# A change to a kernel

A Trainium2 kernel in Tile. Each change is traced through the code before it is run; then its result is given, and at the end why.

## The inputs

From the reference program:

~~~python
D_MODEL = 1024
BATCH = 1
SEQ = 512
DEPTH = 2
CHUNK = 64
Q_BLOCK = 128
D_MIX = D_MODEL
SSD_WIDTH = D_MIX // 2
SSD_HEAD_DIM = 64
SSD_HEADS = SSD_WIDTH // SSD_HEAD_DIM
SSD_GROUPS = 2
SSD_HPG = SSD_HEADS // SSD_GROUPS
SSD_STATE = 128
SSD_CONV = 4
SSD_CONV_DIM = SSD_WIDTH + 2 * SSD_GROUPS * SSD_STATE
SSD_IN = SSD_WIDTH + SSD_CONV_DIM + SSD_HEADS
FOX_WIDTH = D_MIX // 4
FOX_HEAD_DIM = 64
FOX_HEADS = FOX_WIDTH // FOX_HEAD_DIM
FOX_IN = 3 * FOX_WIDTH + FOX_HEADS
SCONV_WIDTH = D_MIX - SSD_WIDTH - FOX_WIDTH
SCONV_K = 3
SCONV_IN = 3 * SCONV_WIDTH
D_IN_PROJ = SSD_IN + FOX_IN + SCONV_IN
D_FF = 2816
ALPHA = (2 * DEPTH) ** 0.25
BETA = (8 * DEPTH) ** -0.25
LN_EPS = 1e-5
RMS_EPS = 1e-5
N_SUB = 3
kernel_name = "hybrid_ssd_fox_shortconv_macaron_deepnorm_adaln"
_first_inputs = setup_inputs
_narrow_inputs = setup_inputs
~~~

The reference program's inputs, by name, type and shape:

~~~text
x: float32 [1, 512, 1024]
c: float32 [1, 1024]
ln_in_g: float32 [1024]
ln_in_b: float32 [1024]
ada_w: float32 [2, 1024, 9216]
ada_b: float32 [2, 9216]
ffn1_w_in: float32 [2, 1024, 5632]
ffn1_w_out: float32 [2, 2816, 1024]
mix_w_in: float32 [2, 1024, 3084]
mix_w_out: float32 [2, 1024, 1024]
ssd_conv_w: float32 [2, 4, 1024]
ssd_conv_b: float32 [2, 1024]
ssd_dt_bias: float32 [2, 8]
ssd_a_log: float32 [2, 8]
ssd_d: float32 [2, 8]
ssd_norm_g: float32 [2, 512]
fox_f_bias: float32 [2, 4]
sconv_w: float32 [2, 3, 256]
ffn2_w_in: float32 [2, 1024, 5632]
ffn2_w_out: float32 [2, 2816, 1024]
ln_g: float32 [2, 3, 1024]
ln_b: float32 [2, 3, 1024]
~~~

## The kernel

This version passes the check below.

~~~python
from contextlib import ExitStack
import concourse.bass as bass
import concourse.tile as tile
from concourse import mybir
from concourse._compat import with_exitstack
from concourse.masks import make_identity
F32 = mybir.dt.float32
F32R = mybir.dt.float32r
BF16 = mybir.dt.bfloat16
AF = mybir.ActivationFunctionType
ALU = mybir.AluOpType
AX = mybir.AxisListType
P = 128
D = 1024
T = 512
NT = T // P
KD = D // P
DFF = 2816
NPAIR = DFF // 256
DEPTH = 2
ALPHA = (2 * DEPTH) ** 0.25
LN_EPS = 1e-5
RMS_EPS = 1e-5
NEG = -1.0e30
NLONG = 30
NTMP = 7
NW = 6
WSZ = 1072
C_Z, C_XS, C_B, C_C, C_DT = 0, 512, 1024, 1280, 1536
C_Q, C_K, C_V, C_F = 1544, 1800, 2056, 2312
C_SB, C_SC, C_SX = 2316, 2572, 2828
@with_exitstack
def trunk(ctx, tc, x, c, ln_in_g, ln_in_b, ada_w, ada_b, ffn1_w_in, ffn1_w_out,
          mix_w_in, mix_w_out, ssd_conv_w, ssd_conv_b, ssd_dt_bias, ssd_a_log,
          ssd_d, ssd_norm_g, fox_f_bias, sconv_w, ffn2_w_in, ffn2_w_out,
          ln_g, ln_b, out):
    nc = tc.nc
    pe, dve, act, pool, sp = nc.tensor, nc.vector, nc.scalar, nc.gpsimd, nc.sync
    const = ctx.enter_context(tc.tile_pool(name="const", bufs=1))
    rawp = ctx.enter_context(tc.tile_pool(name="rawp", bufs=2))
    adap = ctx.enter_context(tc.tile_pool(name="adap", bufs=2))
    whp = ctx.enter_context(tc.tile_pool(name="whp", bufs=NW))
    wlp = ctx.enter_context(tc.tile_pool(name="wlp", bufs=NW))
    lp = ctx.enter_context(tc.tile_pool(name="lp", bufs=NLONG))
    tp = ctx.enter_context(tc.tile_pool(name="tp", bufs=NTMP))
    hp = ctx.enter_context(tc.tile_pool(name="hp", bufs=1))
    sm = ctx.enter_context(tc.tile_pool(name="sm", bufs=4))
    psa = ctx.enter_context(tc.tile_pool(name="psa", bufs=4, space=bass.MemoryType.PSUM))
    psb = ctx.enter_context(tc.tile_pool(name="psb", bufs=4, space=bass.MemoryType.PSUM))
    def pa(shape, name):
        return psa.tile(shape, F32, tag="a", name=name)
    def pb(shape, name):
        return psb.tile(shape, F32, tag="b", name=name)
    def slot(shape, dt, name):
        return lp.tile(shape, dt, tag="s", name=name)
    def tmp(shape, name, dt=F32):
        return tp.tile(shape, dt, tag="t", name=name)
    def mm3(ps, lh, ll, rh, rl, first, last):
        pe.matmul(ps, ll, rh, start=first, stop=False)
        pe.matmul(ps, lh, rl, start=False, stop=False)
        pe.matmul(ps, lh, rh, start=False, stop=last)
    ident = const.tile([P, P], F32, name="ident")
    make_identity(nc, ident)
    identb = const.tile([P, P], BF16, name="identb")
    dve.tensor_copy(identb, ident)
    ones = const.tile([P, P], F32, name="ones")
    pool.memset(ones, 1.0)
    upper = const.tile([P, P], F32, name="upper")
    pool.affine_select(upper, ones, pattern=[[1, P]], compare_op=ALU.is_ge, fill=0.0,
                       base=0, channel_multiplier=-1)
    slowr = const.tile([P, P], F32R, name="slowr")
    slow = const.tile([P, P], F32, name="slow")
    pool.affine_select(slow, ones, pattern=[[-1, P]], compare_op=ALU.is_gt, fill=0.0,
                       base=0, channel_multiplier=1)
    dve.tensor_copy(slowr, slow)
    negm = tmp([P, P], "negm")
    pool.memset(negm, 0.0)
    negmb = const.tile([P, P], BF16, name="negmb")
    pool.affine_select(negm, negm, pattern=[[-1, P]], compare_op=ALU.is_ge, fill=NEG,
                       base=0, channel_multiplier=1)
    dve.tensor_copy(negmb, negm)
    selr = const.tile([4, 4, P], F32R, name="selr")
    dve.tensor_copy(selr, ident[0:4, 0:4].unsqueeze(2).to_broadcast([4, 4, P]))
    mhalf = const.tile([P, 2], F32, name="mhalf")
    pool.memset(mhalf, -0.5)
    sgn12 = const.tile([P, 12], F32, name="sgn12")
    pool.memset(sgn12[:, 0:4], -1.0)
    pool.memset(sgn12[:, 4:12], 1.0)
    cT = const.tile([P, KD], F32, name="cT")
    sp.dma_start(cT, c.rearrange("o (p k) -> p (o k)", k=KD))
    act.activation(cT, cT, AF.Silu)
    xt = [const.tile([P, D], F32, name=f"x{t}") for t in range(NT)]
    def load_x(t):
        sp.dma_start(xt[t], x[0, t * P:(t + 1) * P, :])
    R_CW, R_CB, R_SW, NROW = 72, 104, 112, 118
    vT = [const.tile([P, NROW], F32, name=f"vT{l}") for l in range(DEPTH)]
    lnT = const.tile([P, 112], F32, name="lnT")
    def rows_v(l):
        rows = slot([NROW, P], F32, f"rows{l}")
        act.dma_start(rows[0:72, :], ada_b[l].rearrange("(r p) -> r p", p=P))
        act.dma_start(rows[R_CW:R_CB, :], ssd_conv_w[l].rearrange("k (c p) -> (k c) p", p=P))
        act.dma_start(rows[R_CB:R_SW, :], ssd_conv_b[l].rearrange("(c p) -> c p", p=P))
        act.dma_start(rows[R_SW:NROW, :], sconv_w[l].rearrange("k (c p) -> (k c) p", p=P))
        ps = pb([P, NROW], f"pvt{l}")
        pe.transpose(ps, rows, ident[0:NROW, 0:NROW])
        dve.tensor_copy(vT[l], ps)
    def rows_ln():
        rows = slot([112, P], F32, "rowsl")
        act.dma_start(rows[0:8, :], ln_in_g.rearrange("(r p) -> r p", p=P))
        act.dma_start(rows[8:16, :], ln_in_b.rearrange("(r p) -> r p", p=P))
        act.dma_start(rows[16:64, :], ln_g.rearrange("l j (r p) -> (l j r) p", p=P))
        act.dma_start(rows[64:112, :], ln_b.rearrange("l j (r p) -> (l j r) p", p=P))
        ps = pb([P, 112], "plnt")
        pe.transpose(ps, rows, ident[0:112, 0:112])
        dve.tensor_copy(lnT, ps)
    bias12, na12, dbc = [], [], []
    def small_loads(l):
        b = const.tile([P, 12], F32, name=f"bias12{l}")
        act.dma_start(b[:, 0:4], fox_f_bias[l].partition_broadcast(P))
        act.dma_start(b[:, 4:12], ssd_dt_bias[l].partition_broadcast(P))
        bias12.append(b)
        na = const.tile([P, 12], F32, name=f"na12{l}")
        act.dma_start(na[:, 4:12], ssd_a_log[l].partition_broadcast(P))
        act.activation(na[:, 4:12], na[:, 4:12], AF.Exp)
        dve.tensor_scalar(na[:, 4:12], na[:, 4:12], -1.0, None, op0=ALU.mult)
        pool.memset(na[:, 0:4], -1.0)
        na12.append(na)
        d = const.tile([P, 8], F32, name=f"dbc{l}")
        act.dma_start(d, ssd_d[l].partition_broadcast(P))
        dbc.append(d)
    gates = {}
    aff = {}
    modA = [None] * 7
    modB = [None] * 7
    def ada_acc(l, col):
        w = ada_w[l].rearrange("(p k) f -> p k f", k=KD)
        acc = [slot([P, 512], F32, f"acc{l}_{col}_{h}") for h in range(2)]
        for k in range(KD):
            raw = adap.tile([P, D], F32, tag="ra", name=f"ra{l}_{col}_{k}")
            sp.dma_start(raw, w[:, k, col:col + D])
            for h in range(2):
                rk = raw[:, h * 512:(h + 1) * 512]
                if k == 0:
                    dve.tensor_scalar(acc[h], rk, cT[:, 0:1], None, op0=ALU.mult)
                else:
                    dve.scalar_tensor_tensor(acc[h], rk, cT[:, k:k + 1], acc[h],
                                             op0=ALU.mult, op1=ALU.add)
            yield acc
    def new_mod(s):
        modA[s] = const.tile([P, KD], F32, name=f"modA{s}")
        modB[s] = const.tile([P, KD], F32, name=f"modB{s}")
    def mod_finish(s, a, b, psc, pss):
        l, j = divmod(s, 3)
        g0, b0 = (0, 8) if s == 0 else (8 + 8 * s, 56 + 8 * s)
        r = j * 24
        sc, sh = modA[s][:, a:b], modB[s][:, a:b]
        mt = sm.tile([P, KD], F32, tag="mtmp", name="mtmp")[:, a:b]
        dve.scalar_tensor_tensor(sc, psc, 1.0, vT[l][:, r + 8 + a:r + 8 + b], op0=ALU.add, op1=ALU.add)
        dve.tensor_tensor(sh, pss, vT[l][:, r + a:r + b], ALU.add)
        dve.tensor_tensor(mt, sc, lnT[:, b0 + a:b0 + b], ALU.mult)
        dve.tensor_tensor(sh, sh, mt, ALU.add)
        dve.tensor_tensor(sc, sc, lnT[:, g0 + a:g0 + b], ALU.mult)
    def ada_ss(s):
        l, j = divmod(s, 3)
        new_mod(s)
        pres = []
        for which in (1, 0):
            acc = None
            for acc in ada_acc(l, (j * 3 + which) * D):
                yield
            ps = pb([P, KD], f"pm{s}_{which}")
            for k in range(KD):
                pe.matmul(ps[:, k:k + 1], acc[k // 4][:, (k % 4) * P:(k % 4 + 1) * P], ones[:, 0:1],
                          start=True, stop=True)
            if which == 1:
                sc = sm.tile([P, KD], F32, tag="sc", name="sc", bufs=2)
                dve.tensor_copy(sc, ps)
                ps = sc
            pres.append(ps)
        mod_finish(s, 0, KD, *pres)
    def ada_first(h):
        w = ada_w[0].rearrange("(p k) f -> p k f", k=KD)
        raws = []
        for which, pl, tag in ((1, whp, "wh"), (0, wlp, "wl")):
            c0 = which * D + h * 512
            if h == 0:
                for u in range(4):
                    raw = pl.tile([P, 2, 512], F32, tag=tag, name=f"rf{h}_{which}_{u}")
                    sp.dma_start(raw, w[:, 2 * u:2 * u + 2, c0:c0 + 512])
                    raws += [raw[:, 0, :], raw[:, 1, :]]
            else:
                for k in range(KD):
                    raw = slot([P, 512], F32, f"rf{h}_{which}_{k}")
                    sp.dma_start(raw, w[:, k, c0:c0 + 512])
                    raws.append(raw)
        return raws
    def ada_first_sum(h, raws):
        pres = []
        for which in (1, 0):
            r = raws[(1 - which) * KD:(2 - which) * KD]
            acc = tmp([P, 512], f"af{h}_{which}")
            dve.tensor_scalar(acc, r[0], cT[:, 0:1], None, op0=ALU.mult)
            for k in range(1, KD):
                dve.scalar_tensor_tensor(acc, r[k], cT[:, k:k + 1], acc, op0=ALU.mult, op1=ALU.add)
            ps = pb([P, 4], f"pmf{h}_{which}")
            for k in range(4):
                pe.matmul(ps[:, k:k + 1], acc[:, k * P:(k + 1) * P], ones[:, 0:1], start=True, stop=True)
            if which == 1:
                sc = sm.tile([P, KD], F32, tag="sc", name="sc", bufs=2)
                dve.tensor_copy(sc[:, 0:4], ps)
                ps = sc[:, 0:4]
            pres.append(ps)
        mod_finish(0, h * 4, h * 4 + 4, *pres)
    def ada_gate(s):
        l, j = divmod(s, 3)
        col = (j * 3 + 2) * D
        gate = [slot([P, 512], F32, f"gate{s}_{h}") for h in range(2)]
        for h in range(2):
            sp.dma_start(gate[h], ada_b[l, col + h * 512:col + h * 512 + 512].partition_broadcast(P))
        acc = None
        for acc in ada_acc(l, col):
            yield
        for h in range(2):
            ps = pb([P, 512], f"pg{s}_{h}")
            pe.matmul(ps, ones, acc[h], start=True, stop=True)
            dve.tensor_tensor(gate[h], ps, gate[h], ALU.add)
        gates[s] = gate
    def ln_vectors(s):
        g, b = (ln_in_g, ln_in_b) if s == 0 else (ln_g[(s - 1) // 3, (s - 1) % 3], ln_b[(s - 1) // 3, (s - 1) % 3])
        for n, v in (("g", g), ("b", b)):
            for h in range(2):
                a = slot([P, 512], F32, f"ln{n}{s}_{h}")
                act.dma_start(a, v[h * 512:(h + 1) * 512].partition_broadcast(P))
                aff[s, n, h] = a
    pending = []
    def tick(n=1):
        while pending and n:
            try:
                next(pending[0])
                n -= 1
            except StopIteration:
                pending.pop(0)
    def drain():
        while pending:
            tick()
    def load(w, c0, r0, k, n, name):
        raw = rawp.tile([P, 2048], F32, tag="raw", name="r" + name)
        v = raw[:, :k * n].rearrange("p (k f) -> p k f", f=n)
        sp.dma_start(v, w[r0:r0 + k * P, c0:c0 + n].rearrange("(k p) f -> p k f", p=P))
        return v
    def split(v, name):
        a, b = v.shape[1], v.shape[2]
        wh = whp.tile([P, WSZ], F32R, tag="wh", name="h" + name)[:, :a * b].rearrange("p (a b) -> p a b", b=b)
        wl = wlp.tile([P, WSZ], F32R, tag="wl", name="l" + name)[:, :a * b].rearrange("p (a b) -> p a b", b=b)
        act.activation(wh, v, AF.Copy)
        dve.tensor_tensor(wl, v, wh.bitcast(F32), ALU.subtract)
        return wh, wl
    def cols_unit(w, c0, name):
        v = load(w, c0, 0, KD, 256, name)
        return [split(v[:, :, j * P:(j + 1) * P], f"{name}_{j}") for j in range(2)]
    def rows_unit(w, r0, c0, nk, name):
        v = load(w, c0, r0, nk, 512, name)
        return [split(v[:, 2 * j:2 * j + 2, :], f"{name}_{j}") for j in range(nk // 2)]
    hT = [None, None]
    def new_hT(s):
        hT[0] = hp.tile([P, KD, T], F32R, tag="hh", name=f"hh{s}")
        hT[1] = hp.tile([P, KD, T], F32R, tag="hl", name=f"hl{s}")
    def ln_stat(t, h, st):
        dve.bn_stats(st[:, h, :], xt[t][:, h * 512:(h + 1) * 512])
    def new_st(t):
        return sm.tile([P, 2, 6], F32, tag=f"st{t}", name=f"st{t}", bufs=1)
    def ln_mr(st):
        mv = sm.tile([P, 2], F32, tag="mv", name="mv")
        dve.bn_aggr(mv, st)
        ve = sm.tile([P, 1], F32, tag="ve", name="ve")
        dve.tensor_scalar(ve, mv[:, 1:2], LN_EPS, None, op0=ALU.add)
        rs = sm.tile([P, 1], F32, tag="rs", name="rs")
        pool.tensor_tensor(rs, ve, mhalf[:, 0:1], ALU.pow)
        return mv[:, 0:1], rs
    def finish(t, st):
        mu, rs = ln_mr(st)
        for h in range(2):
            hs = slice(h * 512, (h + 1) * 512)
            xh = xt[t][:, hs]
            dve.scalar_tensor_tensor(xh, xh, mu, aff[6, "g", h], op0=ALU.subtract, op1=ALU.mult)
            dve.scalar_tensor_tensor(xh, xh, rs, aff[6, "b", h], op0=ALU.mult, op1=ALU.add)
            sp.dma_start(out[0, t * P:(t + 1) * P, hs], xh)
    def ln_norm(t, st):
        mu, rs = ln_mr(st)
        dve.tensor_scalar(xt[t], xt[t], mu, rs, op0=ALU.subtract, op1=ALU.mult)
    def modulate(s, t, qq=(0, 1)):
        ts = slice(t * P, (t + 1) * P)
        for q in qq:
            qs = slice(q * 4, q * 4 + 4)
            ps = pb([P, 4, P], f"ptr{s}_{t}_{q}")
            for k in range(4):
                kk = q * 4 + k
                pe.transpose(ps[:, k, :], xt[t][:, kk * P:(kk + 1) * P], ident)
            hf = tmp([P, 4, P], f"hf{s}_{t}_{q}")
            for k in range(4):
                kk = q * 4 + k
                act.activation(hf[:, k, :], ps[:, k, :], AF.Identity,
                               scale=modA[s][:, kk:kk + 1], bias=modB[s][:, kk:kk + 1])
            act.activation(hT[0][:, qs, ts], hf, AF.Copy)
            dve.tensor_tensor(hT[1][:, qs, ts], hf, hT[0][:, qs, ts].bitcast(F32), ALU.subtract)
    def x_affine(s, eng):
        ln_vectors(s)
        for t in range(NT):
            for h in range(2):
                xh = xt[t][:, h * 512:(h + 1) * 512]
                eng.tensor_tensor(xh, xh, aff[s, "g", h], ALU.mult)
                eng.tensor_tensor(xh, xh, aff[s, "b", h], ALU.add)
    def fold(s, ps, t, h, first, half):
        hs = slice(h * 512, (h + 1) * 512)
        gy = tmp([P, 512], "gy")
        if half:
            dve.scalar_tensor_tensor(gy, ps, 0.5, gates[s][h], op0=ALU.mult, op1=ALU.mult)
        else:
            dve.tensor_tensor(gy, ps, gates[s][h], ALU.mult)
        if first:
            dve.scalar_tensor_tensor(xt[t][:, hs], xt[t][:, hs], ALPHA, gy,
                                     op0=ALU.mult, op1=ALU.add)
        else:
            dve.tensor_tensor(xt[t][:, hs], xt[t][:, hs], gy, ALU.add)
    def by_token(ah, al):
        return lambda t: (ah[:, t * P:(t + 1) * P], al[:, t * P:(t + 1) * P])
    def ffn(s, w_in, w_out):
        for gi, grp in enumerate((range(0, 6), range(6, NPAIR))):
            acts = []
            for jp in grp:
                units, banks = [], []
                for which in range(2):
                    if s == 0 and jp == 0:
                        units.append(first_units[which])
                    else:
                        units.append(cols_unit(w_in, which * DFF + jp * 256, f"i{s}_{jp}_{which}"))
                    banks.append([pa([P, T], f"pf{s}_{jp}_{which}_{j}") for j in range(2)])
                    tick(2)
                for (ka, kb) in ((0, 4), (4, 8)) if s == 0 and jp == 0 else ((0, 8),):
                    for (a, b) in ((0, 256), (256, 512)) if jp == 0 and s > 0 else ((0, 512),):
                        for j in range(2):
                            for which in range(2):
                                wh, wl = units[which][j]
                                for k in range(ka, kb):
                                    mm3(banks[which][j][:, a:b], wh[:, k, :], wl[:, k, :],
                                        hT[0][:, k, a:b], hT[1][:, k, a:b], k == 0, k == KD - 1)
                for j in range(2):
                    sg = tmp([P, T], "sg")
                    act.activation(sg, banks[0][j], AF.Silu)
                    af = tmp([P, T], "af")
                    dve.tensor_tensor(af, sg, banks[1][j], ALU.mult)
                    ah = slot([P, T], F32R, f"ah{s}_{jp}_{j}")
                    al = slot([P, T], F32R, f"al{s}_{jp}_{j}")
                    act.activation(ah, af, AF.Copy)
                    dve.tensor_tensor(al, af, ah.bitcast(F32), ALU.subtract)
                    acts.append(by_token(ah, al))
                if jp == 1:
                    x_affine(s, pool)
                    if s == 0:
                        rows_v(1)
                        small_loads(0)
                        small_loads(1)
            last = gi == 1
            if last:
                drain()
                if s == 5:
                    ln_vectors(6)
            out_proj(s, w_out, grp[0] * 256, acts, True, not last, last)
    def out_proj(s, w_out, r0, acts, half, first, last):
        n = len(acts)
        st = [new_st(t) for t in range(NT)] if last else None
        if last and s < 5:
            new_hT(s + 1)
        for h in range(2):
            ws = []
            for a in range(0, n, 4):
                for wh, wl in rows_unit(w_out, r0 + a * P, h * 512, min(4, n - a), f"o{s}_{r0}_{h}_{a}"):
                    ws += [(wh[:, k, :], wl[:, k, :]) for k in range(2)]
            banks = [(pa, pb)[h]([P, 512], f"po{s}_{r0}_{h}_{t}") for t in range(NT)]
            def go(ks, t):
                for k in ks:
                    mm3(banks[t], *acts[k](t), *ws[k], k == 0, k == n - 1)
            nhead = n if not (last and h == 1) else max(0, n - 10)
            for k in range(nhead):
                for t in range(NT):
                    go((k,), t)
            for t in range(NT):
                go(range(nhead, n), t)
                fold(s, banks[t], t, h, first, half)
                if last:
                    ln_stat(t, h, st[t])
                if last and h == 1:
                    if s == 5:
                        finish(t, st[t])
                        continue
                    ln_norm(t, st[t])
                    if t > 0:
                        modulate(s + 1, t - 1)
            if last and h == 1 and s < 5:
                modulate(s + 1, NT - 1)
    def mixer(s, l):
        w_in, w_out = mix_w_in[l], mix_w_out[l]
        def feat(c0, name, epi, halves=False):
            us = cols_unit(w_in, c0, name)
            banks = [pa([P, T], f"pj{name}_{j}") for j in range(2)]
            for (a, b) in (((0, 256), (256, 512)) if halves else ((0, 512),)):
                for j in range(2):
                    wh, wl = us[j]
                    for k in range(KD):
                        mm3(banks[j][:, a:b], wh[:, k, :], wl[:, k, :],
                            hT[0][:, k, a:b], hT[1][:, k, a:b], k == 0, k == KD - 1)
            for j in range(2):
                epi(j, banks[j])
        v_l = vT[l]
        def conv_silu(ci, dst):
            def epi(j, ps):
                cc = ci + j
                w = lambda k: v_l[:, R_CW + k * 8 + cc:R_CW + k * 8 + cc + 1]
                acc = slot([P, T], F32, f"cv{s}_{cc}")
                act.activation(acc, ps, AF.Identity, scale=w(3), bias=v_l[:, R_CB + cc:R_CB + cc + 1])
                for sh in (1, 2, 3):
                    dve.scalar_tensor_tensor(acc[:, sh:], ps[:, :T - sh], w(3 - sh), acc[:, sh:],
                                             op0=ALU.mult, op1=ALU.add)
                silus.append(act.activation(acc, acc, AF.Silu))
                dst[cc] = acc
            return epi
        xbc = {}
        silus = []
        v0 = sm.tile([P, NT, 12], F32, tag="v0", name="v0", bufs=1)
        us = []
        for u in range(2):
            raw = rawp.tile([P, 2048], F32, tag="raw", name=f"rm{s}v{u}")
            v = raw[:, 0:4 * 268].rearrange("p (k f) -> p k f", f=268)
            rs = slice(u * 512, (u + 1) * 512)
            sp.dma_start(v[:, :, 0:260], w_in[rs, C_V:C_V + 260].rearrange("(k p) f -> p k f", p=P))
            sp.dma_start(v[:, :, 260:268], w_in[rs, C_DT:C_DT + 8].rearrange("(k p) f -> p k f", p=P))
            us.append(split(v, f"m{s}v{u}"))
        vv = []
        for t in range(NT):
            ts = slice(t * P, (t + 1) * P)
            ps = pa([P, 268], f"pv{s}_{t}")
            for k in range(KD):
                wh, wl = us[k // 4]
                mm3(ps, hT[0][:, k, ts], hT[1][:, k, ts], wh[:, k % 4, :], wl[:, k % 4, :],
                    k == 0, k == KD - 1)
            dve.tensor_tensor(v0[:, t, :], ps[:, 256:268], bias12[l], ALU.add)
            if t % 2 == 0:
                vv.append(slot([P, 2, 256], F32, f"v{s}_{t}"))
            act.activation(vv[-1][:, t % 2, :], ps[:, 0:256], AF.Copy)
        feat(C_B, f"m{s}b", conv_silu(4, xbc), halves=True)
        feat(C_C, f"m{s}c", conv_silu(6, xbc), halves=True)
        x_affine(s, pool)
        feat(C_XS, f"m{s}x0", conv_silu(0, xbc))
        feat(C_XS + 256, f"m{s}x1", conv_silu(2, xbc))
        btok = []
        for tt in range(2):
            ps = pb([P, 2, 2, P], f"pbt{s}_{tt}")
            for t in range(2):
                for g in range(2):
                    o = (2 * tt + t) * P
                    pe.transpose(ps[:, t, g, :], xbc[4 + g][:, o:o + P], ident)
            b = slot([P, 2, 2, P], F32, f"btok{s}_{tt}")
            act.activation(b, ps, AF.Copy)
            btok.append(b)
        def s48(name):
            return sm.tile([P, NT, 12], F32, tag=name, name=name, bufs=1)
        def b48(v):
            return v[:, None, :].to_broadcast([P, NT, 12])
        av, ee, zz, z2, pp_, dt = (s48(n) for n in ("av", "ee", "zz", "z2", "ppl", "dt"))
        dve.tensor_tensor(v0, v0, b48(sgn12), ALU.mult)
        dve.scalar_tensor_tensor(av, v0, -1.0, v0, op0=ALU.mult, op1=ALU.max)
        ei = act.activation(ee, av, AF.Exp, scale=-1.0)
        for si in silus:
            tc.add_manual_dep(ei.ins, si.ins.name,
                              mybir.DependencyInfo(mybir.DependencyClass.NoSync, mybir.DependencyReason.DATA),
                              reason="one activation table at a time")
        dve.tensor_scalar(av, ee, 2.0, None, op0=ALU.add)
        dve.reciprocal(av, av)
        dve.tensor_tensor(zz, ee, av, ALU.mult)
        dve.tensor_tensor(z2, zz, zz, ALU.mult)
        dve.tensor_scalar(pp_, z2, 1.0 / 17, None, op0=ALU.mult)
        for m in (15, 13, 11, 9, 7, 5, 3):
            dve.scalar_tensor_tensor(pp_, pp_, 1.0 / m, z2, op0=ALU.add, op1=ALU.mult)
        dve.scalar_tensor_tensor(pp_, pp_, 1.0, zz, op0=ALU.add, op1=ALU.mult)
        dve.tensor_scalar(v0, v0, 0.0, None, op0=ALU.max)
        dve.scalar_tensor_tensor(dt, pp_, 2.0, v0, op0=ALU.mult, op1=ALU.add)
        a12 = s48("a12")
        dve.tensor_tensor(a12, dt, b48(na12[l]), ALU.mult)
        dt8 = dt[:, :, 4:12]
        ah, al = s48("a12h"), s48("a12l")
        dve.tensor_copy(ah.bitcast(F32R), a12)
        dve.tensor_tensor(al.bitcast(F32R), a12, ah, ALU.subtract)
        psc = pb([P, 3, NT, 8], f"pcs{s}")
        for i, m in enumerate((upper, ones, slow)):
            pe.matmul(psc[:, i], m, a12[:, :, 4:12], start=True, stop=True)
        edec = sm.tile([P, 3, NT, 8], F32, tag="edec", name="edec", bufs=1)
        act.activation(edec, psc, AF.Exp)
        psf = pb([P, NT, 4], f"pcf{s}")
        pe.matmul(psf, upper, a12[:, :, 0:4], start=True, stop=False)
        for j in range(1, NT):
            pe.matmul(psf[:, j:, :], ones, a12[:, 0:NT - j, 0:4], start=False, stop=j == NT - 1)
        cf = sm.tile([P, NT, 4], F32, tag="cf", name="cf", bufs=1)
        dve.tensor_copy(cf, psf)
        psr = pb([4, T], f"pcr{s}")
        for t in range(NT):
            pe.transpose(psr[:, t * P:(t + 1) * P], cf[:, t, :], ident)
        ncf = tmp([4, T], "ncf")
        dve.tensor_scalar(ncf, psr, -1.0, None, op0=ALU.mult)
        nch = slot([4, T], F32R, "nch")
        ncl = slot([4, T], F32R, "ncl")
        dve.tensor_copy(nch, ncf)
        dve.tensor_tensor(ncl, ncf, nch.bitcast(F32), ALU.subtract)
        xdt, xd = [], []
        for t in range(NT):
            ts = slice(t * P, (t + 1) * P)
            ps = pb([P, 8, 64], f"pxt{s}_{t}")
            for cc in range(4):
                pe.transpose(ps[:, 2 * cc:2 * cc + 2, :], xbc[cc][:, ts], ident)
            if t % 2 == 0:
                xp = adap.tile([P, 2, 8, 64], F32, tag="ra", name=f"xdt{s}_{t}")
            a = xp[:, t % 2]
            b = slot([P, 8, 64], F32, f"xd{s}_{t}")
            dve.tensor_tensor(a, ps, dt8[:, t, :].unsqueeze(2).to_broadcast([P, 8, 64]), ALU.mult)
            dve.tensor_tensor(b, ps, dbc[l].unsqueeze(2).to_broadcast([P, 8, 64]), ALU.mult)
            xdt.append(a)
            xd.append(b)
        zs = []
        def z_proj():
            ws = []
            for u in range(2):
                for wh, wl in rows_unit(w_in, u * 512, C_Z, 4, f"m{s}z{u}"):
                    ws += [(wh[:, k, :], wl[:, k, :]) for k in range(2)]
            banks = [pa([P, 512], f"pz{s}_{t}") for t in range(NT)]
            for t in range(NT):
                ts = slice(t * P, (t + 1) * P)
                for k in range(KD):
                    mm3(banks[t], hT[0][:, k, ts], hT[1][:, k, ts], *ws[k], k == 0, k == KD - 1)
            for t in range(NT):
                z = slot([P, 512], F32, f"zs{s}_{t}")
                act.activation(z, banks[t], AF.Tanh, scale=0.5)
                dve.scalar_tensor_tensor(z, z, 1.0, banks[t], op0=ALU.add, op1=ALU.mult)
                zs.append(z)
        state = []
        yT = []
        ngb_t = slot([P, 512], F32, f"ngb{s}")
        sp.dma_start(ngb_t, ssd_norm_g[l].partition_broadcast(P))
        ms = [None] * NT
        def ssd_decay(i):
            ts = slice(i * P, (i + 1) * P)
            pcb = pb([P, 2, P], f"pbc{s}_{i}")
            for g in range(2):
                pe.matmul(pcb[:, g, :], xbc[4 + g][:, ts], xbc[6 + g][:, ts], start=True, stop=True)
            cbm = tmp([P, 2, P], "cbm")
            dve.tensor_tensor(cbm, pcb, upper[:, None, :].to_broadcast([P, 2, P]), ALU.mult)
            ms[i] = []
            for g in range(2):
                pd = pb([P, 4, P], f"pd{s}_{i}_{g}")
                for n, src in enumerate((ah, al)):
                    am = tmp([P, 4, P], f"am{s}_{i}_{g}_{n}", F32R)
                    pool.tensor_tensor(am, src[:, i, 4 + 4 * g:8 + 4 * g].unsqueeze(2).to_broadcast([P, 4, P]),
                                       upper[:, None, :].to_broadcast([P, 4, P]), ALU.mult)
                    pe.matmul(pd, slowr, am, start=n == 0, stop=n == 1)
                m = tmp([P, 4, P], f"m{s}_{i}_{g}")
                act.activation(m, pd, AF.Exp)
                dve.tensor_tensor(m, m, cbm[:, g:g + 1, :].to_broadcast([P, 4, P]), ALU.mult)
                ms[i].append(m)
        def ssd_state(i):
            xw = tmp([P, 8, 64], f"xw{s}_{i}")
            dve.tensor_tensor(xw, xdt[i], edec[:, 2, i, :].unsqueeze(2).to_broadcast([P, 8, 64]), ALU.mult)
            pss = pb([P, 8, 64], f"pss{s}_{i}")
            for g in range(2):
                pe.matmul(pss[:, 4 * g:4 * g + 4, :], btok[i // 2][:, i % 2, g, :],
                          xw[:, 4 * g:4 * g + 4, :], start=True, stop=True)
            snew = slot([P, 8, 64], F32, f"st{s}_{i}")
            if i == 0:
                act.activation(snew, pss, AF.Copy)
            else:
                dve.tensor_tensor(snew, state[i - 1], edec[:, 1, i, :].unsqueeze(2).to_broadcast([P, 8, 64]),
                                  ALU.mult)
                dve.tensor_tensor(snew, snew, pss, ALU.add)
            state.append(snew)
        def ssd_y(i):
            ts = slice(i * P, (i + 1) * P)
            psy = pb([P, 8, 64], f"py{s}_{i}")
            for h in range(8):
                pe.matmul(psy[:, h, :], ms[i][h // 4][:, h % 4, :], xdt[i][:, h, :], start=True, stop=True)
            dve.tensor_tensor(xd[i], xd[i], psy, ALU.add)
            if i > 0:
                pso = pb([P, 8, 64], f"pyo{s}_{i}")
                for g in range(2):
                    pe.matmul(pso[:, 4 * g:4 * g + 4, :], xbc[6 + g][:, ts],
                              state[i - 1][:, 4 * g:4 * g + 4, :], start=True, stop=True)
                yo = tmp([P, 8, 64], f"yo{s}_{i}")
                dve.tensor_tensor(yo, pso, edec[:, 0, i, :].unsqueeze(2).to_broadcast([P, 8, 64]), ALU.mult)
                dve.tensor_tensor(xd[i], xd[i], yo, ALU.add)
        def ssd_out(i):
            y = xd[i].rearrange("p h d -> p (h d)")
            dve.tensor_tensor(y, y, zs[i], ALU.mult)
            ss = sm.tile([P, 2], F32, tag="ss", name="ss")
            sq = tmp([P, 512], "sq")
            for g in range(2):
                act.activation(sq[:, g * 256:(g + 1) * 256], y[:, g * 256:(g + 1) * 256], AF.Square,
                               scale=0.5, accum_out=ss[:, g:g + 1])
            dve.tensor_scalar(ss, ss, 1.0 / 256, RMS_EPS, op0=ALU.mult, op1=ALU.add)
            rs = sm.tile([P, 2], F32, tag="rs2", name="rs2")
            pool.tensor_tensor(rs, ss, mhalf, ALU.pow)
            for g in range(2):
                gs = slice(g * 256, (g + 1) * 256)
                dve.scalar_tensor_tensor(y[:, gs], y[:, gs], rs[:, g:g + 1], ngb_t[:, gs],
                                         op0=ALU.mult, op1=ALU.mult)
            ps = pb([P, 4, P], f"pyt{s}_{i}")
            for cc in range(4):
                pe.transpose(ps[:, cc, :], y[:, cc * P:(cc + 1) * P], ident)
            yf = tmp([P, 4, P], "yf")
            act.activation(yf, ps, AF.Copy, scale=0.5)
            yh = slot([P, 4, P], F32R, f"yh{s}_{i}")
            yl = slot([P, 4, P], F32R, f"yl{s}_{i}")
            act.activation(yh, yf, AF.Copy)
            dve.tensor_tensor(yl, yf, yh.bitcast(F32), ALU.subtract)
            yT.append((yh, yl))
        qT, kT = [], []
        def q_epi(j, ps):
            q = slot([P, T], F32, f"q{s}_{j}")
            act.activation(q, ps, AF.Copy, scale=0.125)
            qT.append(q)
        def k_epi(j, ps):
            k = slot([P, T], F32, f"k{s}_{j}")
            act.activation(k, ps, AF.Copy)
            kT.append(k)
        fT = []
        def attn(i):
            n = (i + 1) * P
            pso = pb([P, 2, P], f"pfo{s}_{i}")
            probs = [None] * 4
            def scores(h):
                pr, o = h // 2, (h % 2) * 64
                ps = pb([P, T], f"pS{s}_{i}_{h}")
                pe.matmul(ps[:, :n], qT[pr][o:o + 64, i * P:(i + 1) * P], kT[pr][o:o + 64, :n],
                          start=True, stop=False)
                pe.matmul(ps[:, :n], selr[:, h, :], nch[:, :n], start=False, stop=False)
                pe.matmul(ps[:, :n], selr[:, h, :], ncl[:, :n], start=False, stop=False)
                pe.matmul(ps[:, i * P:n], identb, negmb, start=False, stop=True)
                mx = sm.tile([P, 1], F32, tag="mx", name="mx")
                dve.reduce_max(mx, ps[:, :n], axis=AX.X)
                dve.tensor_scalar(mx, mx, -1.0, None, op0=ALU.mult)
                prob = tmp([P, T], "prob")
                sum_ = sm.tile([P, 1], F32, tag="sme", name="sme")
                act.activation(prob[:, :n], ps[:, :n], AF.Exp, bias=mx, accum_out=sum_)
                dve.reciprocal(sum_, sum_)
                dve.tensor_scalar(prob[:, :n], prob[:, :n], sum_, None, op0=ALU.mult)
                probs[h] = prob
            def values(h):
                pr, o = h // 2, (h % 2) * 64
                ps = pb([P, NT, P], f"pPT{s}_{i}_{h}")
                for j in range(i + 1):
                    pe.transpose(ps[:, j, :], probs[h][:, j * P:(j + 1) * P], ident)
                ptt = tmp([P, NT, P], "ptt")
                act.activation(ptt[:, :i + 1, :], ps[:, :i + 1, :], AF.Copy)
                for j in range(i + 1):
                    pe.matmul(pso[o:o + 64, pr, :], vv[j // 2][:, j % 2, h * 64:(h + 1) * 64],
                              ptt[:, j, :], start=j == 0, stop=j == i)
            scores(0)
            for h in range(4):
                if h < 3:
                    scores(h + 1)
                values(h)
            fhl = slot([P, 2, 2, P], F32R, f"fhl{s}_{i}")
            fh, fl = fhl[:, 0], fhl[:, 1]
            act.activation(fh, pso, AF.Copy)
            dve.tensor_tensor(fl, pso, fh.bitcast(F32), ALU.subtract)
            fT.append((fh, fl))
        cS, uS, gT = [], [], []
        def c_epi(j, ps):
            t_ = slot([P, T], F32, f"sc{s}_{j}")
            act.activation(t_, ps, AF.Copy)
            cS.append(t_)
        def x_epi(j, ps):
            u = cS[j]
            dve.tensor_tensor(u, ps, u, ALU.mult)
            w = lambda k: v_l[:, R_SW + 2 * k + j:R_SW + 2 * k + j + 1]
            a = slot([P, T], F32, f"su{s}_{j}")
            dve.tensor_scalar(a, u, w(2), None, op0=ALU.mult)
            for sh in (1, 2):
                dve.scalar_tensor_tensor(a[:, sh:], u[:, :T - sh], w(2 - sh), a[:, sh:],
                                         op0=ALU.mult, op1=ALU.add)
            uS.append(a)
        def b_epi(j, ps):
            a = uS[j]
            dve.tensor_tensor(a, ps, a, ALU.mult)
            gh = slot([P, T], F32R, f"gh{s}_{j}")
            gl = slot([P, T], F32R, f"gl{s}_{j}")
            act.activation(gh, a, AF.Copy)
            dve.tensor_tensor(gl, a, gh.bitcast(F32), ALU.subtract)
            gT.append((gh, gl))
        feat(C_Q, f"m{s}q", q_epi)
        ssd_decay(0)
        ssd_decay(1)
        ssd_state(0)
        ssd_y(0)
        feat(C_K, f"m{s}k", k_epi)
        ssd_decay(2)
        ssd_state(1)
        ssd_y(1)
        z_proj()
        ssd_decay(3)
        ssd_state(2)
        ssd_y(2)
        ssd_y(3)
        attn(0)
        ssd_out(0)
        feat(C_SC, f"m{s}sc", c_epi)
        attn(1)
        ssd_out(1)
        feat(C_SX, f"m{s}sx", x_epi)
        attn(2)
        ssd_out(2)
        feat(C_SB, f"m{s}sb", b_epi)
        attn(3)
        ssd_out(3)
        acts = [(lambda t, k=k: (yT[t][0][:, k, :], yT[t][1][:, k, :])) for k in range(4)]
        acts += [(lambda t, k=k: (fT[t][0][:, k, :], fT[t][1][:, k, :])) for k in range(2)]
        acts += [by_token(*g) for g in gT]
        out_proj(s, w_out, 0, acts, False, True, True)
    st0 = [new_st(t) for t in range(NT)]
    def ln_in(t):
        for h in range(2):
            ln_stat(t, h, st0[t])
        ln_norm(t, st0[t])
    new_mod(0)
    new_hT(0)
    rows_v(0)
    rows_ln()
    for t in range(NT):
        load_x(t)
    raws0 = ada_first(0)
    first_units = [cols_unit(ffn1_w_in[0], which * DFF, f"i0_0_{which}") for which in range(2)]
    raws1 = ada_first(1)
    for t in range(NT):
        ln_in(t)
    ada_first_sum(0, raws0)
    for t in range(NT):
        modulate(0, t, (0,))
    ada_first_sum(1, raws1)
    for t in range(NT):
        modulate(0, t, (1,))
    for s in range(6):
        l, j = divmod(s, 3)
        if j == 0:
            pending += [ada_gate(s), ada_ss(s + 1), ada_gate(s + 1), ada_ss(s + 2)]
            ffn(s, ffn1_w_in[l], ffn1_w_out[l])
        elif j == 1:
            mixer(s, l)
        else:
            pending += [ada_gate(s)] + ([ada_ss(s + 1)] if s < 5 else [])
            ffn(s, ffn2_w_in[l], ffn2_w_out[l])
_INS = ['x', 'c', 'ln_in_g', 'ln_in_b', 'ada_w', 'ada_b', 'ffn1_w_in', 'ffn1_w_out',
        'mix_w_in', 'mix_w_out', 'ssd_conv_w', 'ssd_conv_b', 'ssd_dt_bias', 'ssd_a_log',
        'ssd_d', 'ssd_norm_g', 'fox_f_bias', 'sconv_w', 'ffn2_w_in', 'ffn2_w_out',
        'ln_g', 'ln_b']
_OUTS = [((1, 512, 1024), 'float32')]
def kernel(**inputs):
    import numpy as _np
    import concourse.bacc as _bacc
    import concourse.tile as _tile
    from concourse import mybir as _mybir
    from concourse.bass_utils import run_bass_kernel_spmd as _run
    nc = _bacc.Bacc("TRN2", target_bir_lowering=False, num_devices=1)
    arrays, args = {}, []
    for name in _INS:
        a = _np.ascontiguousarray(inputs[name])
        arrays[f"in_{name}_dram"] = a
        args.append(nc.dram_tensor(f"in_{name}_dram", a.shape, _mybir.dt.from_np(a.dtype), kind="ExternalInput").ap())
    for i, (shape, dtype) in enumerate(_OUTS):
        dt = _mybir.dt.from_np(_np.dtype(dtype))
        args.append(nc.dram_tensor(f"out_{i}_dram", shape, dt, kind="ExternalOutput").ap())
    with _tile.TileContext(nc) as tc:
        trunk(tc, *args)
    r = _run(nc, [arrays], core_ids=[0])
    got = tuple(r.results[0][f"out_{i}_dram"] for i in range(len(_OUTS)))
    return got[0]
~~~

## The check

Each version is built for the chip and then run in the instruction-level simulator with its race detector on. The run must end, and the outputs must be finite and agree with the reference within bounds. A version can fail by a data race, a semaphore race, a deadlock, NaN or inf, wrong values, a read of memory that it has not written, or a refusal by the build. The simulator fills memory that was never written with NaN and refuses most reads of bytes that still belong to an earlier tile. Tile gives a tile its slot at its first write; tiles of one tag take their slots in the order in which the code first writes them, while other ready work may be reordered; a deadlock over slots is found when the kernel is built. The race detector takes semaphore waits and drains, with what follows from them, as order. Queue order serves between TensorE's matmuls and transposes, except in the row-tile case below; on another engine it does not order a compute instruction's write after an earlier compute instruction's read, whatever the distance. It also counts as data races, when nothing orders them, two engines on one PSUM bank and 32-partition quadrant, reads included; two matmuls from different row tiles of one tiling mode into one bank and quadrant; and two Pool instructions in which different Q7 cores both read or both write the same 16 partitions, the cores being counted from each operand's start partition. A wait on an engine's compute instruction covers its earlier compute instructions. Most reads of SBUF or PSUM bytes last written under another tensor's name are refused, padding included.

## Change 1, to the kernel above

~~~diff
--- before.py
+++ after.py
@@ -25,6 +25,7 @@
 NLONG = 30
 NTMP = 7
 NW = 6
+LAG = 3
 WSZ = 1072
 C_Z, C_XS, C_B, C_C, C_DT = 0, 512, 1024, 1280, 1536
 C_Q, C_K, C_V, C_F = 1544, 1800, 2056, 2312
@@ -44,7 +45,7 @@
     lp = ctx.enter_context(tc.tile_pool(name="lp", bufs=NLONG))
     tp = ctx.enter_context(tc.tile_pool(name="tp", bufs=NTMP))
     hp = ctx.enter_context(tc.tile_pool(name="hp", bufs=1))
-    sm = ctx.enter_context(tc.tile_pool(name="sm", bufs=4))
+    sm = ctx.enter_context(tc.tile_pool(name="sm", bufs=3))
     psa = ctx.enter_context(tc.tile_pool(name="psa", bufs=4, space=bass.MemoryType.PSUM))
     psb = ctx.enter_context(tc.tile_pool(name="psb", bufs=4, space=bass.MemoryType.PSUM))
     def pa(shape, name):
@@ -65,6 +66,8 @@
     dve.tensor_copy(identb, ident)
     ones = const.tile([P, P], F32, name="ones")
     pool.memset(ones, 1.0)
+    onesr = const.tile([P, P], F32R, name="onesr")
+    dve.tensor_copy(onesr, ones)
     upper = const.tile([P, P], F32, name="upper")
     pool.affine_select(upper, ones, pattern=[[1, P]], compare_op=ALU.is_ge, fill=0.0,
                        base=0, channel_multiplier=-1)
@@ -79,8 +82,12 @@
     pool.affine_select(negm, negm, pattern=[[-1, P]], compare_op=ALU.is_ge, fill=NEG,
                        base=0, channel_multiplier=1)
     dve.tensor_copy(negmb, negm)
-    selr = const.tile([4, 4, P], F32R, name="selr")
-    dve.tensor_copy(selr, ident[0:4, 0:4].unsqueeze(2).to_broadcast([4, 4, P]))
+    selr = const.tile([36, 4, P], F32R, name="selr")
+    dve.tensor_copy(selr, ident[0:36, 4:8].unsqueeze(2).to_broadcast([36, 4, P]))
+    for o in (0, 32):
+        dve.tensor_copy(selr[o:o + 4], ident[o:o + 4, o:o + 4].unsqueeze(2).to_broadcast([4, 4, P]))
+    cf36 = const.tile([P, NT, 36], F32, name="cf36")
+    pool.memset(cf36, 0.0)
     mhalf = const.tile([P, 2], F32, name="mhalf")
     pool.memset(mhalf, -0.5)
     sgn12 = const.tile([P, 12], F32, name="sgn12")
@@ -101,6 +108,8 @@
         act.dma_start(rows[R_CW:R_CB, :], ssd_conv_w[l].rearrange("k (c p) -> (k c) p", p=P))
         act.dma_start(rows[R_CB:R_SW, :], ssd_conv_b[l].rearrange("(c p) -> c p", p=P))
         act.dma_start(rows[R_SW:NROW, :], sconv_w[l].rearrange("k (c p) -> (k c) p", p=P))
+        return rows
+    def rows_vt(l, rows):
         ps = pb([P, NROW], f"pvt{l}")
         pe.transpose(ps, rows, ident[0:NROW, 0:NROW])
         dve.tensor_copy(vT[l], ps)
@@ -145,6 +154,8 @@
                 else:
                     dve.scalar_tensor_tensor(acc[h], rk, cT[:, k:k + 1], acc[h],
                                              op0=ALU.mult, op1=ALU.add)
+            yield acc
+        for _ in range(LAG):
             yield acc
     def new_mod(s):
         modA[s] = const.tile([P, KD], F32, name=f"modA{s}")
@@ -199,12 +210,16 @@
         for which in (1, 0):
             r = raws[(1 - which) * KD:(2 - which) * KD]
             acc = tmp([P, 512], f"af{h}_{which}")
-            dve.tensor_scalar(acc, r[0], cT[:, 0:1], None, op0=ALU.mult)
-            for k in range(1, KD):
+            k0 = 4 if h == 0 else 0
+            dve.tensor_scalar(acc, r[k0], cT[:, k0:k0 + 1], None, op0=ALU.mult)
+            for k in range(k0 + 1, KD):
                 dve.scalar_tensor_tensor(acc, r[k], cT[:, k:k + 1], acc, op0=ALU.mult, op1=ALU.add)
             ps = pb([P, 4], f"pmf{h}_{which}")
-            for k in range(4):
-                pe.matmul(ps[:, k:k + 1], acc[:, k * P:(k + 1) * P], ones[:, 0:1], start=True, stop=True)
+            for j in range(4):
+                js = slice(j * P, (j + 1) * P)
+                for k in range(k0):
+                    pe.matmul(ps[:, j:j + 1], r[k][:, js], cT[:, k:k + 1], start=k == 0, stop=False)
+                pe.matmul(ps[:, j:j + 1], acc[:, js], ones[:, 0:1], start=k0 == 0, stop=True)
             if which == 1:
                 sc = sm.tile([P, KD], F32, tag="sc", name="sc", bufs=2)
                 dve.tensor_copy(sc[:, 0:4], ps)
@@ -221,8 +236,12 @@
         for acc in ada_acc(l, col):
             yield
         for h in range(2):
+            hi, lo = tmp([P, 512], "gh", F32R), tmp([P, 512], "gl", F32R)
+            act.activation(hi, acc[h], AF.Copy)
+            dve.tensor_tensor(lo, acc[h], hi.bitcast(F32), ALU.subtract)
             ps = pb([P, 512], f"pg{s}_{h}")
-            pe.matmul(ps, ones, acc[h], start=True, stop=True)
+            pe.matmul(ps, onesr, hi, start=True, stop=False)
+            pe.matmul(ps, onesr, lo, start=False, stop=True)
             dve.tensor_tensor(gate[h], ps, gate[h], ALU.add)
         gates[s] = gate
     def ln_vectors(s):
@@ -233,16 +252,24 @@
                 act.dma_start(a, v[h * 512:(h + 1) * 512].partition_broadcast(P))
                 aff[s, n, h] = a
     pending = []
-    def tick(n=1):
-        while pending and n:
+    credit = [0.0, 0.0]
+    def begin(*gens):
+        pending.extend(gens)
+        credit[1] = len(pending) and 2.6 if len(gens) > 2 else 1.5
+    def tick():
+        credit[0] += credit[1]
+        while pending and credit[0] >= 1:
             try:
                 next(pending[0])
-                n -= 1
+                credit[0] -= 1
             except StopIteration:
                 pending.pop(0)
     def drain():
         while pending:
-            tick()
+            try:
+                next(pending[0])
+            except StopIteration:
+                pending.pop(0)
     def load(w, c0, r0, k, n, name):
         raw = rawp.tile([P, 2048], F32, tag="raw", name="r" + name)
         v = raw[:, :k * n].rearrange("p (k f) -> p k f", f=n)
@@ -303,6 +330,15 @@
                                scale=modA[s][:, kk:kk + 1], bias=modB[s][:, kk:kk + 1])
             act.activation(hT[0][:, qs, ts], hf, AF.Copy)
             dve.tensor_tensor(hT[1][:, qs, ts], hf, hT[0][:, qs, ts].bitcast(F32), ALU.subtract)
+    def modulate_all(q):
+        for kk in range(4 * q, 4 * q + 4):
+            ps = pb([P, T], f"ptr0_{kk}")
+            for t in range(NT):
+                pe.transpose(ps[:, t * P:(t + 1) * P], xt[t][:, kk * P:(kk + 1) * P], ident)
+            hf = tmp([P, T], f"hf0_{kk}")
+            act.activation(hf, ps, AF.Identity, scale=modA[0][:, kk:kk + 1], bias=modB[0][:, kk:kk + 1])
+            act.activation(hT[0][:, kk, :], hf, AF.Copy)
+            dve.tensor_tensor(hT[1][:, kk, :], hf, hT[0][:, kk, :].bitcast(F32), ALU.subtract)
     def x_affine(s, eng):
         ln_vectors(s)
         for t in range(NT):
@@ -335,15 +371,18 @@
                     else:
                         units.append(cols_unit(w_in, which * DFF + jp * 256, f"i{s}_{jp}_{which}"))
                     banks.append([pa([P, T], f"pf{s}_{jp}_{which}_{j}") for j in range(2)])
-                    tick(2)
-                for (ka, kb) in ((0, 4), (4, 8)) if s == 0 and jp == 0 else ((0, 8),):
-                    for (a, b) in ((0, 256), (256, 512)) if jp == 0 and s > 0 else ((0, 512),):
-                        for j in range(2):
-                            for which in range(2):
-                                wh, wl = units[which][j]
-                                for k in range(ka, kb):
-                                    mm3(banks[which][j][:, a:b], wh[:, k, :], wl[:, k, :],
-                                        hT[0][:, k, a:b], hT[1][:, k, a:b], k == 0, k == KD - 1)
+                    tick()
+                if s == 0 and jp == 0:
+                    order = [(k, k + 1, 0, T, j, which) for k in range(KD) for which in range(2) for j in range(2)]
+                elif jp == 0:
+                    order = [(0, KD, a, a + 256, j, which) for a in (0, 256) for j in range(2) for which in range(2)]
+                else:
+                    order = [(0, KD, 0, T, j, which) for j in range(2) for which in range(2)]
+                for (ka, kb, a, b, j, which) in order:
+                    wh, wl = units[which][j]
+                    for k in range(ka, kb):
+                        mm3(banks[which][j][:, a:b], wh[:, k, :], wl[:, k, :],
+                            hT[0][:, k, a:b], hT[1][:, k, a:b], k == 0, k == KD - 1)
                 for j in range(2):
                     sg = tmp([P, T], "sg")
                     act.activation(sg, banks[0][j], AF.Silu)
@@ -357,12 +396,13 @@
                 if jp == 1:
                     x_affine(s, pool)
                     if s == 0:
-                        rows_v(1)
+                        rows1 = rows_v(1)
                         small_loads(0)
                         small_loads(1)
+                if s == 0 and jp == 3:
+                    rows_vt(1, rows1)
             last = gi == 1
             if last:
-                drain()
                 if s == 5:
                     ln_vectors(6)
             out_proj(s, w_out, grp[0] * 256, acts, True, not last, last)
@@ -376,6 +416,7 @@
             for a in range(0, n, 4):
                 for wh, wl in rows_unit(w_out, r0 + a * P, h * 512, min(4, n - a), f"o{s}_{r0}_{h}_{a}"):
                     ws += [(wh[:, k, :], wl[:, k, :]) for k in range(2)]
+                tick()
             banks = [(pa, pb)[h]([P, 512], f"po{s}_{r0}_{h}_{t}") for t in range(NT)]
             def go(ks, t):
                 for k in ks:
@@ -394,6 +435,8 @@
                         finish(t, st[t])
                         continue
                     ln_norm(t, st[t])
+                    if t == 0:
+                        drain()
                     if t > 0:
                         modulate(s + 1, t - 1)
             if last and h == 1 and s < 5:
@@ -499,17 +542,14 @@
         pe.matmul(psf, upper, a12[:, :, 0:4], start=True, stop=False)
         for j in range(1, NT):
             pe.matmul(psf[:, j:, :], ones, a12[:, 0:NT - j, 0:4], start=False, stop=j == NT - 1)
-        cf = sm.tile([P, NT, 4], F32, tag="cf", name="cf", bufs=1)
-        dve.tensor_copy(cf, psf)
-        psr = pb([4, T], f"pcr{s}")
+        for o in (0, 32):
+            dve.tensor_scalar(cf36[:, :, o:o + 4], psf, -1.0, None, op0=ALU.mult)
+        psr = pb([36, T], f"pcr{s}")
         for t in range(NT):
-            pe.transpose(psr[:, t * P:(t + 1) * P], cf[:, t, :], ident)
-        ncf = tmp([4, T], "ncf")
-        dve.tensor_scalar(ncf, psr, -1.0, None, op0=ALU.mult)
-        nch = slot([4, T], F32R, "nch")
-        ncl = slot([4, T], F32R, "ncl")
-        dve.tensor_copy(nch, ncf)
-        dve.tensor_tensor(ncl, ncf, nch.bitcast(F32), ALU.subtract)
+            pe.transpose(psr[:, t * P:(t + 1) * P], cf36[:, t, :], ident)
+        ncf = slot([36, T], F32R, "ncf")
+        dve.tensor_copy(ncf, psr)
+        dve.tensor_tensor(ncf[32:36], psr[32:36], ncf[32:36].bitcast(F32), ALU.subtract)
         xdt, xd = [], []
         for t in range(NT):
             ts = slice(t * P, (t + 1) * P)
@@ -637,8 +677,7 @@
                 ps = pb([P, T], f"pS{s}_{i}_{h}")
                 pe.matmul(ps[:, :n], qT[pr][o:o + 64, i * P:(i + 1) * P], kT[pr][o:o + 64, :n],
                           start=True, stop=False)
-                pe.matmul(ps[:, :n], selr[:, h, :], nch[:, :n], start=False, stop=False)
-                pe.matmul(ps[:, :n], selr[:, h, :], ncl[:, :n], start=False, stop=False)
+                pe.matmul(ps[:, :n], selr[:, h, :], ncf[:, :n], start=False, stop=False)
                 pe.matmul(ps[:, i * P:n], identb, negmb, start=False, stop=True)
                 mx = sm.tile([P, 1], F32, tag="mx", name="mx")
                 dve.reduce_max(mx, ps[:, :n], axis=AX.X)
@@ -728,7 +767,7 @@
         ln_norm(t, st0[t])
     new_mod(0)
     new_hT(0)
-    rows_v(0)
+    rows_vt(0, rows_v(0))
     rows_ln()
     for t in range(NT):
         load_x(t)
@@ -738,20 +777,18 @@
     for t in range(NT):
         ln_in(t)
     ada_first_sum(0, raws0)
-    for t in range(NT):
-        modulate(0, t, (0,))
+    modulate_all(0)
     ada_first_sum(1, raws1)
-    for t in range(NT):
-        modulate(0, t, (1,))
+    modulate_all(1)
     for s in range(6):
         l, j = divmod(s, 3)
         if j == 0:
-            pending += [ada_gate(s), ada_ss(s + 1), ada_gate(s + 1), ada_ss(s + 2)]
+            begin(ada_gate(s), ada_ss(s + 1), ada_gate(s + 1), ada_ss(s + 2))
             ffn(s, ffn1_w_in[l], ffn1_w_out[l])
         elif j == 1:
             mixer(s, l)
         else:
-            pending += [ada_gate(s)] + ([ada_ss(s + 1)] if s < 5 else [])
+            begin(ada_gate(s), *([ada_ss(s + 1)] if s < 5 else []))
             ffn(s, ffn2_w_in[l], ffn2_w_out[l])
 _INS = ['x', 'c', 'ln_in_g', 'ln_in_b', 'ada_w', 'ada_b', 'ffn1_w_in', 'ffn1_w_out',
         'mix_w_in', 'mix_w_out', 'ssd_conv_w', 'ssd_conv_b', 'ssd_dt_bias', 'ssd_a_log',
~~~

### Trace

1. Hunks in order.
- `LAG = 3`; `sm` bufs 4 to 3 (tags mtmp, mv, ve, rs, ss, rs2, mx, sme).
- New consts `onesr`, `selr` [36,4,128], `cf36` [128,4,36].
- `rows_v` split; `rows_vt` transposes into a tag "b" PSUM tile.
- `ada_acc` yields three more times.
- `ada_first_sum`: k 0..3 on TensorE for h=0.
- `ada_gate`: `hi`, `lo` in tag "t", two matmuls.
- `begin` and `tick` run on credit; `drain` calls `next` directly.
- `modulate_all`: tags "b" and "t", `hT`.
- `ffn`: matmul order, `rows_vt(1, rows1)` at jp 3, `drain()` removed.
- `out_proj`: `tick()` per weight unit, `drain()` at t==0, h==1, last.
- Mixer: `cf36`, `psr` [36,512], `ncf`; one bias matmul.
- Main sequence uses the new helpers.

2. Generator lengths. `ada_acc` yields 8+3=11 times. `ada_gate` takes 11 nexts and its tail runs on the 12th call. `ada_ss` takes 22 nexts: the which=1 tail runs inside next 12, the final tail on call 23. A call ending in StopIteration costs no credit but needs credit of at least 1.

3. Tick counts per `ffn`. Group 0: 12 ticks, then `out_proj` with n=12, a=0,4,8, so ticks 13-15 (h=0) and 16-18 (h=1). Group 1: ticks 19-28, then n=10, ticks 29-31 and 32-34. Each tick in `out_proj` precedes the `banks = ...` line of its h.

4. s=0, rate 2.6. Is `gates[0]` set before the first `fold`? Tick 4 gives 10.4 credits, tick 5 gives 13, so the tail runs at tick 5; the first `fold` follows tick 15. The chain needs 66 nexts plus one credit: 26 ticks give 67.6. `ada_ss(1)` ends at tick 14 (34 credits: 13 ticks give 33.8) and reads `vT[0]`. `ada_ss(2)` ends at tick 26. After that `pending` is empty and credit reaches about 88.4-66=22.4.

5. Carried credit. `begin` does not reset `credit[0]`. The mixer's `out_proj` has n=8: 4 ticks at 2.6, so credit is about 32.8 on entering s=2. There the rate is 1.5 and the chain is 33 nexts. Tick 1 gives 34.3, enough for all 33 with 1.3 left, so `ada_gate(2)` and `ada_ss(3)` are traced whole at jp=0, which=0. `ada_ss(3)` reads `vT[1]`, written by `rows_vt(1, rows1)` at s=0, jp=3. After s=2 credit is about 50.8; s=3 starts at 53.4 and finishes 66 nexts by tick 7 (69). s=5 runs its gate at tick 1. Every `drain()` finds `pending` empty, so no "b" tile is requested while the four h=1 banks are open, and `modA[s+1]` exists before `modulate`.

6. Slot cycles from the bursts. At s=2 tick 1, `cols_unit` which=0 holds 2 "wh", 2 "wl" slots of 6. The burst uses "ra" (2 slots; the mixer's `xdt` pairs were read by `ssd_y(3)`, traced earlier), each raw released by its own VectorE reads. It needs `gate` 2 plus `acc` 2 in "s", and each `acc` pair is freed by instructions of its tail that need only "b" and "t" slots. None of it waits on the FFN matmuls traced later. Mixer tiles are released by the mixer's `out_proj`, traced earlier.

7. Peak of tag "s" (30 slots) at s=0. At ticks 13-18: `acts` 24, gate0 2, `acc` 2 make 28. `ada_gate(1)` starts at tick 14, when `ada_ss(1)`'s acc has been summed: gate1 2 plus acc 2 gives 24+2+2+2=30. `aff` tiles were consumed by `x_affine` at jp=1 and `rows1` at jp=3. The ss(1) acc release needs one "b" slot and `pm1_1`/`sc`, all available. So 30 of 30 fits. Gate1's tail needs 45 credits: tick 17 gives 44.2, tick 18 gives 46.8. At tick 18 `ada_ss(2)` starts and takes 2 more "s" slots; gate1's acc is freed by the `hi`/`lo` reads just before it. `pg1_0`, `pg1_1` are written and read before the h=1 banks are traced. The count stays at 30. The original also held gate0, gate1 and an acc there (24 nexts per 12 ticks, so only gate0 and ss1); the new peak is higher but rests on the count above.

8. Weight slots in that window. n=12 needs 6 "wh" and 6 "wl"; h=1's splits wait on h=0's matmuls, traced earlier. Ticks between units add VectorE work that needs no weight slot. Group 1 at s=0: acts 20, gate0, gate1, acc: 26. At s=3 gate3 and gate4 are live from tick 1, with `aff` 4 at jp=1 and few acts; at jp=5 the count is 24+4=28. At s=5: acts 20, gate 2, `ln_vectors(6)` 4.

9. Startup. `raws0` holds 4 "wh" and 4 "wl"; `first_units` which=0 takes the last two, which=1 waits until `raws0` is read. Now TensorE also reads `r[0..3]`; those matmuls need `cT` and a "b" slot. The which=1 split sits on VectorE and ScalarE ahead in trace order as before, and Tile reorders ready work. Values: `r[k][:, js]` as lhsT against `cT[:, k]` gives the sum over p of w·c, fp32 with fp32. Each column's group closes before the next `start=True`, and the Trainium skill page "PSUM — Partial Sum Buffer" states that a start clears bits, not data, so finished columns survive. For h=1, `k0=0` gives start=True on the single matmul.

10. `ffn` order at s=0, jp=0 interleaves four groups, each in its own "a" bank with `k == 0` first. `modulate_all` writes `hT[0][:, kk, :]` for kk 0..7, all 512 tokens, and each `ps` is exactly 2 KiB.

11. Selector. `ident[0:36, 4:8]` has ones at rows 4..7, so `selr` rows 4..7 are not zero; rows 0..3 and 32..35 are overwritten with the identity. Do rows 4..7 add anything? `cf36` columns 4..31 stay at the memset zero, so `psr` and `ncf` rows 4..31 are 0 and the products vanish. Row h holds the F32R copy of -cf; row 32+h holds `psr - ncf`, the residual. The sum is hi+lo as before. Partition starts are 0 and 32; the subtract takes one PSUM input and one SBUF input, both from 32. All 36 rows of `ncf` are written by the copy before any read. The K=36 matmul starts at row 0 in the same bank as the K=64 one at o=64, then the K=128 mask matmul. The page "TensorE: Matmul & The Clock Gate" places the row tile at the operands' start partition. For odd h a 64-row tile at row 64 is followed by a 36-row operand at row 0, both [.,128 columns]. If 36 rows round up to a 64-row tile, these are different row tiles of one tiling mode in one bank; the old K=4 operand fitted a 32-row mode, a different one. The PSUM page warns that different row tiles into one bank need software synchronisation, and Tile gives TensorE pairs queue order only. No line between `pe.matmul(ps[:, :n], qT[pr][o:o + 64, ...` and `pe.matmul(ps[:, :n], selr[:, h, :], ncf[:, :n]` orders them. Tiles come in 32-row strips, so 36 rows need two strips: a 64×128 tile at row 0.

12. `sm` at 3: `mx`, `sme`, `mv`, `rs` are each consumed shortly after writing. SBUF grows by about 1 KiB for `onesr` and `cf36`; `selr` stays 2 KiB per partition.

13. Weighing. Slots close tightly at 30 of 30, values hold. The fault is step 11: in `scores(1)` of `attn(0)`, layer 0, the row-64 score matmul and the row-0 bias matmul write bank `pS1_0_1`, all quadrants, with only queue order. The forecast is a data race there.

Verdict before the run: it fails with a data race (chance of passing: 22 in 100).

### Result

The version failed with a data race.

~~~text
PsumBankConflict: PSUM bank conflict (core 0): PE WRITE(pS1_0_1_4191) and the earlier PE WRITE(pS1_0_1_4191) both use PSUM bank 5, partitions 0-31, and nothing orders them: the earlier instruction is PE instruction #2440 and engine PE is only synchronized with PE instructions through #2425. PSUM collision: two Tensor Engine matmuls from different row tiles (stationary operands at SBUF partitions 64 and 0, tiling mode 64x128) write the same PSUM bank quadrant (partitions 0-127 and 0-127) without ordering. The PE array runs different row tiles of one tiling mode concurrently; on trn2 this is NRT error 1004 (PSUM_COLLISION) at 4 or more fp32 columns per matmul and silently wrong sums at 1-2 columns.
Prior Instruction I-4192 :  PE Matmult wait:S[DVE_49]>=477 out=[dt.float32@pS1_0_1_4191_set:[[512, 128], [1, 128]]] in=[dt.float32@k1_0_3928_set+32768:[[512, 64], [1, 128]], dt.float32@q1_0_3797_set+32768:[[512, 64], [1, 128]]] start_tensor_calc=True stop_tensor_calc=False tile_size=(64, 128) tile_position=(64, 0) 
Current Instruction I-4193 :  PE Matmult out=[dt.float32@pS1_0_1_4191_set:[[512, 128], [1, 128]]] in=[dt.float32r@ncf_3698_set:[[512, 36], [1, 128]], dt.float32r@selr_112_set+128:[[512, 36], [1, 128]]] start_tensor_calc=False stop_tensor_calc=False tile_size=(64, 128) tile_position=(0, 0) 
~~~

## Trying a fix

Step 11 found this: I-4192 is the score matmul at row 64, I-4193 the 36-row bias matmul at row 0, both 64x128 in `pS1_0_1`. The bias needs another tiling mode: 68 rows require a 128-row tile. The wider `cf36` moves to tag "t", since SBUF is nearly full.

~~~diff
--- before.py
+++ after.py
@@ -83,10 +83,8 @@
                        base=0, channel_multiplier=1)
     dve.tensor_copy(negmb, negm)
-    selr = const.tile([36, 4, P], F32R, name="selr")
-    dve.tensor_copy(selr, ident[0:36, 4:8].unsqueeze(2).to_broadcast([36, 4, P]))
-    for o in (0, 32):
+    selr = const.tile([68, 4, P], F32R, name="selr")
+    dve.tensor_copy(selr, ident[0:68, 4:8].unsqueeze(2).to_broadcast([68, 4, P]))
+    for o in (0, 64):
         dve.tensor_copy(selr[o:o + 4], ident[o:o + 4, o:o + 4].unsqueeze(2).to_broadcast([4, 4, P]))
-    cf36 = const.tile([P, NT, 36], F32, name="cf36")
-    pool.memset(cf36, 0.0)
     mhalf = const.tile([P, 2], F32, name="mhalf")
     pool.memset(mhalf, -0.5)
@@ -543,12 +541,14 @@
         for j in range(1, NT):
             pe.matmul(psf[:, j:, :], ones, a12[:, 0:NT - j, 0:4], start=False, stop=j == NT - 1)
-        for o in (0, 32):
-            dve.tensor_scalar(cf36[:, :, o:o + 4], psf, -1.0, None, op0=ALU.mult)
-        psr = pb([36, T], f"pcr{s}")
+        cf68 = tmp([P, NT, 68], f"cf68{s}")
+        pool.memset(cf68, 0.0)
+        for o in (0, 64):
+            dve.tensor_scalar(cf68[:, :, o:o + 4], psf, -1.0, None, op0=ALU.mult)
+        psr = pb([68, T], f"pcr{s}")
         for t in range(NT):
-            pe.transpose(psr[:, t * P:(t + 1) * P], cf36[:, t, :], ident)
-        ncf = slot([36, T], F32R, "ncf")
+            pe.transpose(psr[:, t * P:(t + 1) * P], cf68[:, t, :], ident)
+        ncf = slot([68, T], F32R, "ncf")
         dve.tensor_copy(ncf, psr)
-        dve.tensor_tensor(ncf[32:36], psr[32:36], ncf[32:36].bitcast(F32), ALU.subtract)
+        dve.tensor_tensor(ncf[64:68], psr[64:68], ncf[64:68].bitcast(F32), ALU.subtract)
         xdt, xd = [], []
         for t in range(NT):
~~~

The 68-row bias matmul takes a 128-row tile, the mode of the mask matmul that already shared this bank, so no two row tiles of one mode meet. Rows 4 to 63 of `ncf` stay zero and the residual pairs with identity rows 64 to 67. The 1088-byte `cf68` fits a 2048-byte "t" slot and is released by the transposes. The remaining risk is a second fault hidden behind the first. Chance of passing: 85 in 100.

The patched version passed the check.

The run passed, so the patched version builds and its outputs agree with the reference; it was not run on a chip. It cures the fault and keeps the single bias matmul, giving up only the once-zeroed `cf36`: Pool now clears a "t" tile in each mixer. "The bias needs another tiling mode" is too strong, since a shared row tile would also serve. That 68 rows get a 128-row tile was inferred and is not printed.

## Why change 1 failed

The rule comes from the message and from the Trainium skill page "PSUM — Partial Sum Buffer": different row tiles of one tiling mode must be synchronised before they write one bank and quadrant. Head 0 was safe because both its matmuls start at row 0. The kernel before the change likely was safe because 4 rows take a 32-row mode; no tile size is printed for them. A chip would be harmed: both sources give error 1004 at 4 or more fp32 columns.

The trace in hindsight. Step 11 decided it. Its rounding of 36 rows to a 64-row tile was an inference, which `tile_size=(64, 128)` confirms. Its 32-row mode for the old 4-row operand remains a guess. Step 13 named the right tile.

Step 7 is false in "The original also held gate0, gate1 and an acc there": 24 nexts cover `ada_gate(0)` (8) and `ada_ss(1)` (16), so gate1 had not started. Step 7 also names the wrong tile for the release at tick 14: that `acc` pair belongs to which=0 and is freed by the matmuls into `pm1_0`, while `pm1_1` and `sc` were traced at tick 9. Step 8's 26 for group 1 at s=0 is too high in trace order: `ada_ss(2)` ends at tick 26, when `acts` holds 12 tiles, so the 20 sit beside the two gates alone, 24 in all.

Both versions were built, which settles the slot doubts of steps 6 to 8: there is no deadlock over slots. The sum of high part and residual in step 11 is borne out by the patched version, which keeps it with the residual moved to rows 64 to 67 and passes on values.

To carry over. When a change alters the row count or start partition of a matmul that accumulates into a shared PSUM bank, work out the tile size and row position of each neighbouring matmul for every head offset. Two matmuls from different row tiles of one tiling mode that write one bank and quadrant need a common start partition, a different mode for one of them, a wait or an explicit drain between them, or outputs in different banks or quadrants.
